# A change to a kernel

A Trainium2 kernel in raw Bass. Each change is traced through the code before it is run; then its result is given, and at the end why.

## The inputs

From the reference program:

~~~python
D_MODEL = 1024
BATCH = 1
SEQ = 256
DEPTH = 2
M_HEADS = 4
M_HEAD_DIM = 128
M_WIDTH = M_HEADS * M_HEAD_DIM
M_CHUNK = 128
CONV_WIDTH = 4
A_HEADS = 8
A_HEAD_DIM = 64
A_WIDTH = A_HEADS * A_HEAD_DIM
MOBA_BLOCK = 256
MOBA_TOPK = 3
Q_CHUNK = 16
REL_BUCKETS = 32
REL_MAX_DIST = 1024
D_FF_DENSE = 2816
N_EXPERTS = 8
TOP_K = 2
D_FF_EXPERT = 3584
N_DENSE = (DEPTH + 1) // 2
N_MOE = DEPTH // 2
EPS = 1e-6
IN_SIZES = (M_WIDTH, M_WIDTH, M_WIDTH, M_WIDTH, M_HEADS, M_HEADS, A_WIDTH, A_WIDTH, A_WIDTH, D_MODEL, D_MODEL)
IN_WIDTH = sum(IN_SIZES)
kernel_name = 'hybrid_mlstm_moba_moe_block'
_drawn_inputs = setup_inputs
def setup_inputs(seed: int = 0) -> dict:
    key = jax.random.key(seed)
    ks = jax.random.split(key, 24)
    f32 = jnp.float32
    def w(k, shape, fan_in):
        return jax.random.normal(k, shape, f32) * (fan_in ** -0.5)
    def gain(k, shape):
        return 1.0 + 0.05 * jax.random.normal(k, shape, f32)
    return {
        'x': jax.random.normal(ks[0], (BATCH, SEQ, D_MODEL), f32),
        'rel_bias': 0.1 * jax.random.normal(ks[1], (REL_BUCKETS, A_HEADS), f32),
        'mix_norm_g': gain(ks[2], (DEPTH, D_MODEL)),
        'w_in': w(ks[3], (DEPTH, D_MODEL, IN_WIDTH), D_MODEL),
        'conv_w': w(ks[4], (DEPTH, CONV_WIDTH, 2 * M_WIDTH), CONV_WIDTH),
        'conv_b': 0.02 * jax.random.normal(ks[5], (DEPTH, 2 * M_WIDTH), f32),
        'igate_b': 0.1 * jax.random.normal(ks[6], (DEPTH, M_HEADS), f32),
        'fgate_b': 3.0 + 3.0 * jax.random.uniform(ks[7], (DEPTH, M_HEADS), f32),
        'mlstm_norm_g': gain(ks[8], (DEPTH, M_WIDTH)),
        'q_norm_g': gain(ks[9], (DEPTH, A_HEAD_DIM)),
        'k_norm_g': gain(ks[10], (DEPTH, A_HEAD_DIM)),
        'w_branch_a': w(ks[11], (DEPTH, M_WIDTH, D_MODEL), M_WIDTH),
        'w_branch_b': w(ks[12], (DEPTH, A_WIDTH, D_MODEL), A_WIDTH),
        'w_out': w(ks[13], (DEPTH, D_MODEL, D_MODEL), D_MODEL),
        'ffn_norm_g': gain(ks[14], (DEPTH, D_MODEL)),
        'dense_w_gate': w(ks[15], (N_DENSE, D_MODEL, D_FF_DENSE), D_MODEL),
        'dense_w_up': w(ks[16], (N_DENSE, D_MODEL, D_FF_DENSE), D_MODEL),
        'dense_w_down': w(ks[17], (N_DENSE, D_FF_DENSE, D_MODEL), D_FF_DENSE),
        'router_w': w(ks[18], (N_MOE, D_MODEL, N_EXPERTS), D_MODEL),
        'expert_w_gate': w(ks[19], (N_MOE, N_EXPERTS, D_MODEL, D_FF_EXPERT), D_MODEL),
        'expert_w_up': w(ks[20], (N_MOE, N_EXPERTS, D_MODEL, D_FF_EXPERT), D_MODEL),
        'expert_w_down': w(ks[21], (N_MOE, N_EXPERTS, D_FF_EXPERT, D_MODEL), D_FF_EXPERT),
    }
def setup_inputs(seed=0):
    import zlib
    import numpy as np
    out = dict(_drawn_inputs(seed))
    spreads = {}
    factors = {'igate_b': 64.0, 'q_norm_g': 4.535, 'k_norm_g': 3.655}
    for name, (base, spread) in spreads.items():
        noise = np.random.default_rng([zlib.crc32(name.encode()), seed]).standard_normal(out[name].shape)
        drawn = base * np.exp(spread * noise) if base else spread * noise
        out[name] = jnp.asarray(drawn.astype(out[name].dtype))
    for name, factor in factors.items():
        out[name] = (out[name] * factor).astype(out[name].dtype)
    return out
~~~

## The kernel

This version passes the check below. Parts that the changes do not touch are left out, as marked.

~~~python
from contextlib import ExitStack
import concourse.bass as bass
from concourse import mybir
F32 = mybir.dt.float32
F32R = mybir.dt.float32r
I32 = mybir.dt.int32
ALU = mybir.AluOpType
ACT = mybir.ActivationFunctionType
AX = mybir.AxisListType.X
P = 128
D = 1024
KT = D // P
S = 256
A = S // P
# ... lines 15 to 27 left out
AHEAD = 4
COLS = 512
MIX = 60
# ... lines 31 to 47 left out
R_MIXG, R_FFNG, R_CONVW, R_CONVB, R_MNG, R_QG, R_KG = 0, 16, 32, 96, 112, 120, 122
NVEC = 124
BT = 384
def ffn_order(widths):
    order, at = [], 0
# ... lines 53 to 62 left out
def program(nc, x_in, rel_bias, mix_norm_g, w_in, conv_w, conv_b, igate_b, fgate_b, mlstm_norm_g,
# ... lines 64 to 66 left out
    with ExitStack() as ctx:
        def sb(name, shape, dt=F32):
            return ctx.enter_context(nc.sbuf_tensor(name, shape, dt))
        def sem(name):
            return ctx.enter_context(nc.semaphore(name))
# ... lines 72 to 76 left out
        hT_hi = sb("hT_hi", [P, KT, S], F32R)
        hT_lo = sb("hT_lo", [P, KT, S], F32R)
# ... lines 79 to 89 left out
        pick = sb("pick", [P, A, P], F32R)
        table = sb("table", [P, A, 3, JOBS])
        cur = sb("cur", [P, A, 4])
        from_row = sb("from_row", [P, 1], I32)
# ... lines 94 to 102 left out
        def mb(name, shape, dt=F32):
            return mix.enter_context(nc.sbuf_tensor(name, shape, dt))
# ... lines 105 to 114 left out
        def fb(name, shape, dt=F32):
            return ffn.enter_context(nc.sbuf_tensor(name, shape, dt))
# ... lines 117 to 122 left out
        def eb(name, shape, dt=F32):
            return moe.enter_context(nc.sbuf_tensor(name, shape, dt))
# ... lines 125 to 153 left out
        ob = v
# ... lines 155 to 157 left out
        pB = ctx.enter_context(nc.psum_tensor("pB", [P, 4, 512], F32))
# ... lines 159 to 171 left out
        B4, B5, B6, B7 = [pB[:, i, :] for i in range(4)]
# ... lines 173 to 219 left out
        def turns(order):
            at = {}
# ... lines 222 to 231 left out
        def _(sp):
# ... lines 233 to 236 left out
            rows = [(R_FFNG, ffn_norm_g.rearrange("l (k p) -> (l k) p", p=P)),
# ... lines 238 to 247 left out
            def load(u, src, shape):
                if u >= RAW:
                    sp.wait_ge(s["w_lo_done"], 2 * (u - RAW) + 2)
                dst = unit_slot(u).rearrange("p (k n) -> p k n", k=shape)
                sp.dma_start(dst, src).then_inc(w_loaded[u % RAW], 16)
            def k_major(w, u, c0, cols):
                wv = w.rearrange("(k p) n -> p k n", p=P)
                kn = UNIT // cols
                for i in range(w.shape[0] // P // kn):
                    load(u + i, wv[:, kn * i:kn * (i + 1), c0:c0 + cols], kn)
            def first_chunk():
                wv = w_in[0].rearrange("(k p) n -> p k n", p=P)
                for q, landed in enumerate((s["first_landed"], w_loaded[0])):
                    sp.dma_start(raw_slot(q).rearrange("p (k n) -> p k n", k=2),
                                 wv[:, 2 * q:2 * q + 2, Q0:Q0 + COLS]).then_inc(landed, 16)
                load(1, wv[:, 4:8, Q0:Q0 + COLS], 4)
            def n_major(w, u, k0, kn):
                wv = w.rearrange("(k p) n -> p k n", p=P)
                for i in range(kn // 2):
                    load(u + i, wv[:, k0 + 2 * i:k0 + 2 * i + 2, :], 2)
            def halved(w, u, k0):
                wv = w.rearrange("(k p) (h n) -> p h k n", p=P, h=2)
                sp.wait_ge(s["w_lo_done"], 2 * (u - RAW) + 2)
                sp.dma_start(unit_slot(u).rearrange("p (h k n) -> p h k n", h=2, k=2),
                             wv[:, :, k0:k0 + 2, :]).then_inc(w_loaded[u % RAW], 16)
            def dense():
                for kind, c, at, n in dense_order:
# ... lines 275 to 279 left out
                    else:
                        k_major((dense_gate if kind == "gate" else dense_up)[0], u, COLS * c, DENSE_W[c])
            def expert(e, j, first=False):
                gate, up, down = [w[0][bass.ds(e, 1)].rearrange("e (k p) n -> p (e k) n", p=P)
                                  for w in (expert_gate, expert_up, expert_down)]
                for kind, c, at, n in expert_order:
                    for q in range(n):
                        r = at + q
                        if kind == "down":
                            src = down[:, 4 * c + q:4 * c + q + 1, :]
                        else:
                            src = (gate if kind == "gate" else up)[:, 2 * q:2 * q + 2, COLS * c:COLS * (c + 1)]
                        if first and r < 2 * RAW:
                            sp.wait_ge(s["w_lo_done"], EX0 + r - 2 * RAW + 1)
                        elif first and r < RING:
# ... lines 295 to 300 left out
            for layer in range(NL):
                for i, c0 in enumerate(CHUNK_COLS):
# ... lines 303 to 306 left out
                    k_major(w_in[layer], (M0[layer] + 4 * i) // 2, c0, COLS)
                u = (M0[layer] + 4 * NCH) // 2
                for half in range(2):
# ... lines 310 to 317 stand in the diff
            with sp.Fori(1, NE) as e:
                expert(e, e)
# ... lines 320 to 330 left out
        def _(g):
# ... lines 332 to 358 left out
            for n in range(2 * A):
                g.dma_start(result_rows[P * n:P * (n + 1), :].rearrange("p (b c) -> p b c", c=P),
                            zeros[:].unsqueeze(1).broadcast_to([P, D // P, P])).then_inc(s["zeros_stored"], 16)
# ... lines 362 to 366 left out
            def move_rows(j):
                g.wait_ge(s["from_ready"], j + 1)
# ... lines 369 to 373 left out
                g.wait_ge(s["slot_ready"], j + 1)
# ... lines 375 to 393 left out
        tok, tok_spare, slot_spare = ids[:, 0:A], ids[:, 2:2 + A], ids[:, 4:5]
# ... lines 395 to 408 left out
        def _(pe):
            mm = nc.tensor.matmul
            def piece(m, work, j=0, between=None):
                pe.wait_ge(s["w_lo_done"], piece_count(m, j))
                hi, lo = w_hi[:, m % PARTS, :], w_lo[:, m % PARTS, :]
                for g, (o, (lh, ll), cols, first, swap) in enumerate(work):
                    if between and g == between[0]:
                        between[1]()
                    for n, (l, r) in enumerate(((lh, hi), (lh, lo), (ll, hi))):
                        r = r[:, cols[0]:cols[1]]
                        ins = mm(o, r if swap else l, l if swap else r, start=first and n == 0, stop=True,
                                 skip_group_check=True)
# ... lines 421 to 423 left out
            def chunk_piece(m, q, cols, banks, hi, lo, tiles, j=0, between=None):
                kn = PIECE // cols
                piece(m, [(banks[a][:, 0:cols], left(hi, lo, kn * q + i, a), (cols * i, cols * (i + 1)),
                           q == 0 and i == 0, False) for i in range(kn) for a in range(tiles)], j, between)
# ... lines 428 to 430 left out
            def turn(o, src, first=True):
                return mm(o, src, ident, is_transpose=True, start=first, stop=True, skip_group_check=True)
# ... lines 433 to 439 left out
            mm(B3[:, R_MIXG:R_FFNG], vec_rows[R_MIXG:R_FFNG, :], ident[R_MIXG:R_FFNG, R_MIXG:R_FFNG],
               is_transpose=True, start=True, stop=True, skip_group_check=True).then_inc(s["vec_psum"], 1)
# ... lines 442 to 458 left out
            def narrow(q, wq):
                pe.wait_ge(s["wg_lo_done"], wq)
                for k in range(KT):
                    pe.wait_ge(s["hT_lo_done"], 4 * q + k // 2 + 1)
                    mm(B2[0:16, 0:S], wg[:, k, :], hT_hi[:, k, :], start=(k == 0), stop=True, skip_group_check=True)
                    ins = mm(B2[0:8, 0:S], wg_hi[:, k, :], hT_lo[:, k, :], start=False, stop=True,
                             skip_group_check=True)
# ... lines 466 to 472 left out
            def halves(p4, half):
                return [p4[:, 2 * (1 - half) + a, :] for a in range(A)]
            def mixer(layer):
# ... lines 476 to 479 left out
                def chunks(a, b):
                    for t in range(a, b):
                        i, q = t // 4, t % 4
                        banks = [pA[:, 2 * (i % 2) + n, :] for n in range(2)]
                        if t < 4:
                            pe.wait_ge(s["hT_lo_done"], 8 * layer + t + 1)
                        if q == 0 and i >= 2:
                            pe.wait_ge(s["lin_evac"], NCH * layer + i - 1)
                        if t == 4:
                            pe.wait_ge(s["gate_pre"], layer + 1)
                        if i < 2:
                            piece(m0 + t, [(banks[f // 2][:, S * (f % 2):S * (f % 2 + 1)],
                                            (hT_hi[:, 2 * q + k, :], hT_lo[:, 2 * q + k, :]),
                                            (COLS * k + P * f, COLS * k + P * (f + 1)),
                                            q == 0 and k == 0 and f % 2 == 0, True)
                                           for k in range(2) for f in range(4)])
                        else:
                            chunk_piece(m0 + t, q, COLS, banks, hT_hi, hT_lo, A)
                at = 1 if layer else 3
# ... lines 499 to 507 left out
                if layer == 0:
                    pe.wait_ge(s["in_vec"], 16 * 4)
                    pe.wait_ge(s["in_qk"], 16 * 4)
                    turn(B4[:, 0:P], vec_rows).then_inc(s["vec_psum"], 1)
                    pe.wait_ge(s["in_cst"], 16)
                    pe.wait_ge(s["in_bias"], 16 * 7)
                    mm(B6[0:AH, 0:BT], rb_sb, hot_sb, start=True, stop=True).then_inc(s["brow_psum"], 1)
                pe.wait_ge(s["lf_ready"], layer + 1)
                mm(B5[:, 0:8], block_of(TRIU), LF, start=True, stop=True).then_inc(s["cum_psum"], 1)
# ... lines 517 to 527 left out
                mm(B7[:, 0:8], block_of(LAST), ST0, start=True, stop=True).then_inc(s["mulast_psum"], 1)
                chunks(9, 19)
                pe.wait_ge(s["qk_ready"], layer + 1)
                for a in range(A):
                    for h in range(MH):
                        tok = slice(P * a, P * (a + 1))
# ... lines 534 to 547 left out
                for h in range(MH):
                    mm(B6[:, P * h:P * (h + 1)], kw[:, h, :], v[:, 0, MD * h:MD * (h + 1)], start=(h == 0), stop=True,
                       skip_group_check=True)
# ... lines 551 to 585 left out
                def logits(pair):
                    if pair == 0:
                        pe.wait_ge(s["qaT_ready"], 2 * layer + 2)
                    else:
                        pe.wait_ge(s["L_ready"], AH * layer + 2 * pair)
                    for i in range(2):
                        lanes = slice(AD * i, AD * (i + 1))
                        mm(pB[:, i, 0:P], qaT[lanes, pair, 0:P], kaT[lanes, pair, 0:P], start=True, stop=True,
                           skip_group_check=True)
                    for i in range(2):
                        lanes = slice(AD * i, AD * (i + 1))
                        mm(pB[:, i, P:P + S], qaT[lanes, pair, P:S], kaT[lanes, pair, :], start=False, stop=True,
                           skip_group_check=True).then_inc(s["lg_psum"], 1)
                def turn_probs(h):
# ... lines 600 to 603 left out
                    for b in range(3):
                        ins = turn(B6[:, P * b:P * (b + 1)], L[h % 2][:, P * b:P * (b + 1)], b == 0)
                    ins.then_inc(s["PT_psum"], 1)
                def weigh(h):
                    n = AH * layer + h
                    pe.wait_ge(s["PT_ready"], n + 1)
                    if h == 4:
                        pe.wait_ge(s["o_evac"], 2 * layer + 1)
                    pt = PT[h % 2]
                    o = bank_as(B7, A, 4, AD)
                    vh = slice(AD * h, AD * (h + 1))
                    mm(o[:, 0, h % 4, :], pt[:, 0:P], av[:, 0, vh], start=(h % 4 == 0), stop=True, skip_group_check=True)
                    mm(o[:, 1, h % 4, :], pt[:, P:2 * P], av[:, 0, vh], start=False, stop=True, skip_group_check=True)
# ... lines 617 to 642 stand in the diff
                    for b in range(2):
                        for i in range(2):
                            for a in range(A):
                                k = 4 * half + 2 * b + i
                                ins = turn(pA[:, 2 * half + b, S * i + P * a:S * i + P * (a + 1)],
                                           ga[:, a, P * k:P * (k + 1)], i == 0 and a == 0)
                        ins.then_inc(s["yT_psum"], 1)
# ... lines 650 to 669 stand in the diff
            ta = turns(dense_order)
            for kind, c, at, n in dense_order:
                if kind == "gate" and c:
# ... lines 673 to 678 left out
                for q in range(n):
                    m = DN0 + at + q
                    if kind == "down" and c == len(DENSE_W) - 1:
                        piece(m, [(halves(pB, q)[a], left(aT_hi[:, c % 2], aT_lo[:, c % 2], i, a),
                                   (COLS * i, COLS * (i + 1)), False, False) for i in range(2) for a in range(A)])
                    elif kind == "down":
                        row_piece(m, q, c == 0 and q == 0, [[halves(pB, h)[a] for h in range(2)] for a in range(A)],
                                  aT_hi[:, c % 2], aT_lo[:, c % 2], A)
                    else:
                        if kind == "gate" and c == 0:
                            pe.wait_ge(s["hT_lo_done"], 4 + q + 1)
                        banks = [pA[:, (0 if kind == "gate" else 2) + a, :] for a in range(A)]
                        chunk_piece(m, q, DENSE_W[c], banks, hT_hi, hT_lo, A)
                    for cc, pos in ta.items():
                        if pos == at + q:
                            pe.wait_ge(s["act_done"], cc + 1)
                            for b in range(2):
                                for i in range(2 if DENSE_W[cc] == COLS else 1):
                                    for a in range(A):
                                        k = (2 * b + i) if DENSE_W[cc] == COLS else b
# ... lines 699 to 712 left out
            for a in range(A):
                ins = mm(B5[:, 16:24], block_of(ONES), sel[:, a, :], start=False, stop=True, skip_group_check=True)
# ... lines 715 to 719 left out
            def gather(j):
                pe.wait_ge(s["pick_ready"], j + 1)
                for b in range(2):
                    o = bank_as(pB[:, 1 + b, :], 4, P)
                    for i in range(4):
                        k = 4 * b + i
                        for n, (a, src) in enumerate(((0, g_hi), (1, g_hi), (0, g_lo), (1, g_lo))):
                            ins = mm(o[:, i, :], src[:, a, P * k:P * (k + 1)], pick[:, a, :],
                                     start=(i == 0 and n == 0), stop=True, skip_group_check=True)
                    ins.then_inc(s["gather_psum"], 1)
            def gather_rows(j):
                pe.wait_ge(s["rows_gathered"], 16 * j)
                for b in range(2):
                    for i in range(4):
                        k = 4 * b + i
                        ins = turn(pB[:, 1 + b, P * i:P * (i + 1)], xg_rows[:, P * k:P * (k + 1)], i == 0)
                    ins.then_inc(s["gather_psum"], 1)
            def last_piece(m, q, half, j):
                pe.wait_ge(s["w_lo_done"], piece_count(m, j))
                c = (NCX - 1) % 2
                cols = slice(512 * half, 512 * (half + 1))
                for l, r in ((ex_hi, w_hi), (ex_hi, w_lo), (ex_lo, w_hi)):
# ... lines 742 to 762 stand in the diff
                for a in range(A):
                    o = pA[:, a, :] if half else pB[:, 1 + a, :]
                    for n, src in enumerate((hT_hi, hT_lo)):
                        ins = mm(bank_as(o, 4, P), spread[:, a, :], y_half(src, half), start=(n == 0), stop=(n == 1))
                    ins.then_inc(s["scatter_psum"], 1)
            def job(j, first=False, last=False):
                for kind, c, at, n in expert_order:
                    if kind == "gate":
# ... lines 771 to 773 left out
                    if kind == "down":
                        pe.wait_ge(s["aT_lo_done"], T0 + NCX * j + c + 1)
                        if c == 0 and not first:
                            pe.wait_ge(s["y_rows_done"], 2 * j)
                    if last and c == NCX - 1 and kind == "down":
                        for half in range(2):
                            for q in range(n):
                                last_piece(EX0 + at + q, q, half, j)
                        continue
                    for q in range(n):
                        m = EX0 + at + q
                        if kind == "gate" and c == 0 and q % 2 == 0:
# ... lines 786 to 788 left out
                        else:
                            chunk_piece(m, q, COLS, [B0 if kind == "gate" else B1], hT_hi, hT_lo, 1, j=j)
                        for cc, pos in te.items():
                            if pos == at + q:
                                pe.wait_ge(s["act_done"], D0 + NCX * j + cc + 1)
                                pe.wait_ge(s["aT_lo_done"], T0 + NCX * j + cc)
# ... lines 795 to 802 stand in the diff
                            gather_rows(j + 1)
                if last:
# ... lines 805 to 808 left out
            job(0, first=True)
# ... lines 810 to 812 left out
            job(middle + 1, last=True)
        @block.scalar
        def _(eng):
# ... lines 816 to 822 left out
            cap = [EX0 + FFE + AHEAD]
            def split_to(m_end, j=0):
                while nxt[0] < min(m_end, cap[0]):
                    m = nxt[0]
                    wait_loaded(eng, m, j)
                    if m >= PARTS:
                        eng.wait_ge(s["w_used"], piece_count(m - PARTS, j))
                    f(w_hi[:, m % PARTS, :], raw_slot(m),
                      ACT.Copy).then_inc(s["w_hi_done"], 1)
                    nxt[0] += 1
            def after(m, j=0):
                split_to(m + 1 + AHEAD, j)
                eng.wait_ge(s["w_used"], piece_count(m, j))
# ... lines 836 to 874 left out
            def mixer(layer):
# ... lines 876 to 909 left out
                for a in range(A):
                    eng.wait_ge(s["sT_psum"], A * layer + a + 1)
                    f(sT[:, a], bank_as(pB[:, a, :], MH, P), ACT.Copy).then_inc(s["sT_ready"], 1)
# ... lines 913 to 916 left out
                f(caug[:, :, MD], B7[:, 0:MH], ACT.Copy).then_inc(s["c_ready"], 1)
# ... lines 918 to 932 left out
                split_to(m0 + 29 + AHEAD)
                def gate(i):
                    after(m0 + 4 * i + 3)
                    i2 = i - 7
                    dst = ga if i2 < 2 else gb
                    f(dst[:, :, 512 * (i2 % 2):512 * (i2 % 2 + 1)], pA[:, 2 * (i % 2):2 * (i % 2) + 2, :],
                      ACT.Sigmoid).then_inc(s["lin_evac"], 1)
                for b in range(2):
                    eng.wait_ge(s["haT_psum"], 2 * layer + b + 1)
                    for i in range(2):
                        h = 2 * b + i
                        ins = f(haT_hi[:, h, :], pB[:, 2 + b, S * i:S * (i + 1)], ACT.Copy,
                                scale=col(R_MNG + MH * layer + h))
                    ins.then_inc(s["haT_hi_done"], 1)
                gate(7)
                split_to(m0 + 32 + AHEAD)
                for w, (dst, row) in enumerate(((qaT, R_QG), (kaT, R_KG))):
                    eng.wait_ge(s["qaT_psum"], 2 * layer + w + 1)
                    f(dst, pB[:, 2 * w:2 * w + 2, :].rearrange("p b (t c) -> p (b t) c", t=2), ACT.Copy,
                      scale=col(row + layer)).then_inc(s["qaT_ready"], 1)
                split_to(m0 + 35 + AHEAD)
                for h in range(AH):
# ... lines 955 to 957 left out
                        ins = f(L[h % 2][:, c0:c1], L[h % 2][:, c0:c1], ACT.Exp, bias=MX[:, 2 * h + t:2 * h + t + 1],
                                accum_out=SUMS[:, 2 * h + t:2 * h + t + 1])
# ... lines 960 to 984 stand in the diff
            eng.wait_ge(s["vec_zero"], 1)
            eng.dma_start(vec_rows[R_MIXG:R_FFNG, :], mix_norm_g.rearrange("l (k p) -> (l k) p", p=P))\
# ... lines 987 to 993 left out
            for t in range(FFD):
                for c, w in enumerate(DENSE_W):
                    if t == en["gate", c]:
                        after(DN0 + t)
# ... lines 998 to 1000 left out
                    if t == ta[c]:
                        after(DN0 + t)
                        for b in range(2):
                            eng.wait_ge(s["aT_psum"], 2 * c + b + 1)
                            k = w // COLS + 1
                            f(aT_hi[:, c % 2, k * b:k * (b + 1), :], bank_as(pA[:, 2 + b, :], k, S),
                              ACT.Copy).then_inc(s["aT_hi_done"], 1)
            split_to(DN0 + FFD + AHEAD)
            for half in range(2):
                after(DN0 + FFD - 2 + half)
# ... lines 1011 to 1023 left out
            def gathered(j):
                for b in range(2):
                    eng.wait_ge(s["gather_psum"], 2 * j + b + 1)
                    for i in range(4):
                        k = 4 * b + i
                        ins = f(hT_hi[:, k, 0:P], pB[:, 1 + b, P * i:P * (i + 1)], ACT.Copy,
                                scale=col(R_FFNG + KT + k))
                    ins.then_inc(s["xg_hi_done"], 1)
            def output_hi():
                for half in range(2):
                    eng.wait_ge(s["half_used"], 4 * half + 4)
                    f(y_half(hT_hi, half), bank_as(pA[:, 2 + half, :], 4, P), ACT.Copy,
                      scale=gslot).then_inc(s["y_hi_done"], 1)
            def output_rows(j, first):
                eng.wait_ge(s["slot_ready"], j + 1)
                if not first:
# ... lines 1040 to 1043 left out
            def job(j, first=False, last=False):
                if last:
                    cap[0] = EX0 + FFE
                for t in range(FFE):
                    for c in range(NCX):
                        if t == ee["gate", c]:
                            after(EX0 + t, j)
                            eng.wait_ge(s["act_done"], D0 + NCX * j + c)
                            f(ex_sg[:], B0, ACT.Silu).then_inc(s["silu_done"], 1)
                        if t == te[c]:
                            after(EX0 + t, j)
                            eng.wait_ge(s["aT_psum"], T0 + NCX * j + c + 1)
                            f(ex_hi[:, c % 2], bank_as(B4, 4, P), ACT.Copy).then_inc(s["aT_hi_done"], 1)
# ... lines 1057 to 1063 stand in the diff
                        after(EX0 + t, j)
                        gathered(j + 1)
                if not last:
                    after(EX0 + FFE - 1, j)
                    nxt[0] -= FFE
                    output_rows(j, first)
# ... lines 1070 to 1074 left out
            job(0, first=True)
# ... lines 1076 to 1078 left out
            job(middle + 1, last=True)
        @block.vector
        def _(eng):
# ... lines 1082 to 1088 left out
            cap = [EX0 + FFE + AHEAD]
            def split_to(m_end, j=0):
                while nxt[0] < min(m_end, cap[0]):
                    m = nxt[0]
                    eng.wait_ge(s["w_hi_done"], piece_count(m, j))
                    tt(w_lo[:, m % PARTS, :], raw_slot(m),
                       w_hi[:, m % PARTS, :].bitcast(F32), ALU.subtract).then_inc(s["w_lo_done"], 1)
                    nxt[0] += 1
            def after(m, j=0):
                split_to(m + 1 + AHEAD, j)
                eng.wait_ge(s["w_used"], piece_count(m, j))
# ... lines 1100 to 1120 left out
            def mixer(layer):
# ... lines 1122 to 1197 left out
                for a in range(A):
# ... lines 1199 to 1217 left out
                    if a == 0:
                        link(ins)
                        split_to(m0 + 26 + AHEAD)
                ins.then_inc(s["cell_ss"], 1)
                split_to(m0 + 27 + AHEAD)
# ... lines 1223 to 1225 left out
                tt(sov, sov, CRMS.unsqueeze(2).broadcast_to([P, A * MH, MD]), ALU.mult).then_inc(s["ha_ready"], 1)
# ... lines 1227 to 1229 left out
                split_to(m0 + 29 + AHEAD)
                for b in range(2):
                    eng.wait_ge(s["haT_hi_done"], 2 * layer + b + 1)
                    for i in range(2):
                        h = 2 * b + i
                        ins = stt(haT_lo[:, h, :], pB[:, 2 + b, S * i:S * (i + 1)], col(R_MNG + MH * layer + h),
# ... lines 1236 to 1238 left out
                link(nc.vector.reciprocal(QRMS, QRMS))
                qkh = aqk[:].rearrange("p w a (h d) -> p (w a h) d", h=AH)
                tt(qkh, qkh, QRMS.unsqueeze(2).broadcast_to([P, 4 * AH, AD]), ALU.mult).then_inc(s["qkn_ready"], 1)
# ... lines 1242 to 1248 stand in the diff
                    o, l = pB[:, h % 2, :], L[h % 2]
                    if n == 0:
                        eng.wait_ge(s["toep_loaded"], 16)
# ... lines 1252 to 1254 left out
                    nc.vector.tensor_reduce(MX[:, 2 * h:2 * h + 1], l[:, 0:P], AX, ALU.max)
                    link(nc.vector.tensor_reduce(MX[:, 2 * h + 1:2 * h + 2], l[:, P:P + S], AX, ALU.max))
                    ts(MX[:, 2 * h:2 * h + 2], MX[:, 2 * h:2 * h + 2], -1.0, None, ALU.mult).then_inc(s["L_ready"], 1)
# ... lines 1258 to 1264 stand in the diff
                        o4 = bank_as(B7, A, 4, AD)
                        for a in range(A):
                            r = sums.rearrange("p (h a) -> p a h", a=A)[:, a, :].unsqueeze(2).broadcast_to([P, 4, AD])
# ... lines 1268 to 1274 stand in the diff
                       obT_hi[:, 2 * b:2 * b + 2, :].bitcast(F32), ALU.subtract).then_inc(s["obT_lo_done"], 1)
                eng.wait_ge(s["lin_evac"], NCH * (layer + 1))
                def part(t, a, half):
                    return t[:, a, 512 * half:512 * (half + 1)]
                for half in range(2):
                    after(m0 + 45 + 2 * half)
                    for a in range(A):
                        ins = tt(part(ga, a, half), halves(pA, half)[a], part(ga, a, half), ALU.mult)
                link(ins)
                after(m0 + 49)
                for a in range(A):
                    link(tt(part(gb, a, 0), halves(pB, 0)[a], part(gb, a, 0), ALU.mult))
                    ins = tt(part(ga, a, 0), part(ga, a, 0), part(gb, a, 0), ALU.add)
                ins.then_inc(s["y_ready"], 1)
                for b in range(4):
                    if b == 2:
                        eng.wait_ge(s["w_used"], piece_count(m0 + 51, 0))
                        for a in range(A):
# ... lines 1293 to 1305 stand in the diff
            def add_banks(half):
                for a in range(A):
                    y = x[:, a, 512 * half:512 * (half + 1)]
                    tt(y, halves(pB, half)[a], y, ALU.add).then_inc(s["x_ready"], 1)
# ... lines 1310 to 1316 left out
            for t in range(FFD):
                for c, w in enumerate(DENSE_W):
                    if t == en["up", c]:
                        after(DN0 + t)
# ... lines 1321 to 1326 left out
                    if t == ta[c]:
                        after(DN0 + t)
                        for b in range(2):
                            k = w // COLS + 1
# ... lines 1331 to 1394 left out
            def choose(j):
                hj = sm(104, JOBS)
                prod = sm(120, 3 * A * JOBS).rearrange("p (a e) -> p a e", e=JOBS)
                hw = hj.unsqueeze(1).broadcast_to([P, 3 * A, JOBS])
# ... lines 1399 to 1406 left out
                lk(nc.vector.tensor_reduce(cur[:, :, 0:3], prod.rearrange("p (a i) e -> p a i e", a=A), AX, ALU.add))
                assert ch[0] == CHOOSE
                for a in range(A):
                    ins = ts(pick[:, a, :], cst[:, IOTA, :], cur[:, a, 0:1], None, ALU.is_equal)
                ins.then_inc(s["pick_ready"], 1)
            def choose_first():
                for a in range(A):
# ... lines 1414 to 1419 stand in the diff
            NCX, D0 = len(EXPERT_W), len(DENSE_W)
            T0 = 2 * D0
            def gathered(j):
                for b in range(2):
                    eng.wait_ge(s["xg_hi_done"], 2 * j + b + 1)
                    for i in range(4):
                        k = 4 * b + i
                        ins = stt(hT_lo[:, k, 0:P], pB[:, 1 + b, P * i:P * (i + 1)], col(R_FFNG + KT + k),
                                  hT_hi[:, k, 0:P].bitcast(F32), ALU.mult, ALU.subtract)
                    ins.then_inc(s["xg_lo_done"], 1)
            def output_lo():
                for half in range(2):
                    eng.wait_ge(s["y_hi_done"], half + 1)
                    stt(y_half(hT_lo, half), bank_as(pA[:, 2 + half, :], 4, P), gslot,
                        y_half(hT_hi, half).bitcast(F32), ALU.mult, ALU.subtract).then_inc(s["y_lo_done"], 1)
            def add_half(half):
                for a in range(A):
                    eng.wait_ge(s["scatter_psum"], 2 * half + a + 1)
                    y = x[:, a, 512 * half:512 * (half + 1)]
                    tt(y, pA[:, a, :] if half else pB[:, 1 + a, :], y, ALU.add).then_inc(s["added"], 1)
# ... lines 1440 to 1442 left out
            def job(j, first=False, last=False):
                if last:
                    cap[0] = EX0 + FFE
                for t in range(FFE):
                    for c in range(NCX):
                        if t == ee["up", c]:
                            after(EX0 + t, j)
# ... lines 1450 to 1452 left out
                        if t == te[c]:
                            after(EX0 + t, j)
                            eng.wait_ge(s["aT_hi_done"], T0 + NCX * j + c + 1)
                            tt(ex_lo[:, c % 2], bank_as(B4, 4, P), ex_hi[:, c % 2].bitcast(F32),
# ... lines 1457 to 1475 stand in the diff
                    if t == 75 and not last:
                        after(EX0 + t, j)
                        gathered(j + 1)
                if not last:
                    after(EX0 + FFE - 1, j)
# ... lines 1481 to 1483 left out
                if last:
# ... lines 1485 to 1488 left out
            split_to(EX0 + AHEAD)
            gathered(0)
            job(0, first=True)
# ... lines 1492 to 1494 left out
            job(middle + 1, last=True)
# ... lines 1496 to 1539 left out
~~~

## The check

Each version is built for the chip and then run in the instruction-level simulator with its race detector on. The run must end, and the outputs must be finite and agree with the reference within bounds. A version can fail by a data race, a semaphore race, a deadlock, NaN or inf, wrong values, a read of memory that it has not written, or a refusal by the build. The simulator fills memory that was never written with NaN and refuses most reads of bytes that still belong to an earlier tile.

## Change 1, to the kernel above

~~~diff
--- before.py
+++ after.py
@@ -310,8 +310,10 @@
                     k_major(w_branch_a[layer], u + half, COLS * half, COLS)
                 for half in range(2):
                     k_major(w_branch_b[layer], u + 2 + half, COLS * half, COLS)
-                for half in range(2):
-                    k_major(w_out[layer], u + 4 + 2 * half, COLS * half, COLS)
+                wv = w_out[layer].rearrange("(k p) n -> p k n", p=P)
+                for i in range(2):
+                    for half in range(2):
+                        load(u + 4 + 2 * i + half, wv[:, 4 * i:4 * i + 4, COLS * half:COLS * (half + 1)], 4)
                 if layer == 0:
                     dense()
             expert(0, 0, first=True)
@@ -617,26 +619,26 @@
                     mm(o[:, 1, h % 4, :], pt[:, 2 * P:3 * P], av[:, 1, vh], start=False, stop=True,
                        skip_group_check=True).then_inc(s["o_psum"], 1)
                 logits(0)
-                chunks(34, 35)
+                chunks(34, 36)
                 for pair in range(AH // 2):
                     h = 2 * pair
                     turn_probs(h)
-                    chunks(35 + h, 36 + h)
+                    chunks(36 + h, 37 + h)
                     turn_probs(h + 1)
                     if pair + 1 < AH // 2:
                         logits(pair + 1)
                     weigh(h)
-                    chunks(36 + h, 37 + h)
+                    chunks(37 + h, 38 + h)
                     weigh(h + 1)
-                chunks(43, 44)
-                pe.wait_ge(s["o_evac"], 2 * layer + 2)
-                for b in range(2):
-                    for i in range(2):
-                        for a in range(A):
-                            t = 2 * b + i
-                            ins = turn(pB[:, b, S * i + P * a:S * i + P * (a + 1)], ob[:, a, P * t:P * (t + 1)],
-                                       i == 0 and a == 0)
-                    ins.then_inc(s["obT_psum"], 1)
+                def turn_ob():
+                    pe.wait_ge(s["o_evac"], 2 * layer + 2)
+                    for b in range(2):
+                        for i in range(2):
+                            for a in range(A):
+                                n = 2 * b + i
+                                ins = turn(pB[:, b, S * i + P * a:S * i + P * (a + 1)], ob[:, a, P * n:P * (n + 1)],
+                                           i == 0 and a == 0)
+                        ins.then_inc(s["obT_psum"], 1)
                 t = 44
                 def turn_y(half):
                     pe.wait_ge(s["y_ready"], 2 * layer + half + 1)
@@ -650,20 +652,22 @@
                 for n, (hi, lo, p4, done) in enumerate(((haT_hi, haT_lo, pA, "haT_lo_done"),
                                                         (obT_hi, obT_lo, pB, "obT_lo_done"))):
                     pe.wait_ge(s[done], 2 * layer + 2)
+                    turn_between = {(0, 0, 1): (2, turn_ob), (1, 1, 1): (2, lambda: turn_y(0))}
                     for half in range(2):
                         if n == 0:
                             pe.wait_ge(s["lin_evac"], NCH * layer + NCH - 1 + half)
                         for q in range(2):
                             chunk_piece(m0 + t, q, COLS, halves(p4, half), hi, lo, A,
-                                        between=(2, lambda: turn_y(0)) if (n, half, q) == (1, 1, 1) else None)
+                                        between=turn_between.get((n, half, q)))
                             t += 1
-                for half in range(2):
-                    for q in range(4):
-                        if half == 0:
-                            pe.wait_ge(s["h_parts"], 4 * layer + q + 1)
-                        chunk_piece(m0 + t, q, COLS, halves(pB, half), hT_hi, hT_lo, A,
-                                    between=(1, lambda: turn_y(1)) if (half, q) == (0, 1) else None)
-                        t += 1
+                for pair in range(2):
+                    for half in range(2):
+                        for q in (2 * pair, 2 * pair + 1):
+                            if half == 0:
+                                pe.wait_ge(s["h_parts"], 4 * layer + q + 1)
+                            chunk_piece(m0 + t, q, COLS, halves(pB, half), hT_hi, hT_lo, A,
+                                        between=(1, lambda: turn_y(1)) if (half, q) == (1, 0) else None)
+                            t += 1
             one_col = one[:]
             mixer(0)
             normed_turns(1)
@@ -742,21 +746,23 @@
                     ins = mm(pA[:, 2 + half, :], l[:, c, q, :], r[:, m % PARTS, cols], start=False, stop=True,
                              skip_group_check=True)
                 ins.then_inc(s["half_used"], 1)
-            def slots(j, rows):
-                pe.wait_ge(s["first_cur"], 1)
-                pe.wait_ge(s["pick_ready"], j + 1)
-                if not rows:
+            def slots(rows):
+                if rows:
+                    pe.wait_ge(s["first_cur"], 1)
                     for a in range(A):
-                        turn(B7[:, P * a:P * (a + 1)], pick[:, a, :].bitcast(F32), a == 0)
-                for a in range(A):
-                    ins = mm(B7[:, S:S + 2], pick[:, a, :].bitcast(F32), cur[:, a, 1:3], start=(rows and a == 0),
-                             stop=True, skip_group_check=True)
+                        ins = slot_row(a)
+                else:
+                    for a in range(A):
+                        ins = turn(B7[:, P * a:P * (a + 1)], pick[:, a, :].bitcast(F32), a == 0)
                 ins.then_inc(s["slot_psum"], 1)
+            def slot_row(a):
+                return mm(B7[:, S:S + 3], pick[:, a, :].bitcast(F32), cur[:, a, 1:4], start=(a == 0),
+                          stop=True, skip_group_check=True)
             def next_rows(j):
                 pe.wait_ge(s["pick_ready"], j + 1)
-                for a in range(A):
-                    ins = mm(B7[:, S + 4:S + 5], pick[:, a, :].bitcast(F32), tok[:, a:a + 1], start=(a == 0),
-                             stop=True, skip_group_check=True)
+                pe.wait_ge(s["slot_ready"], j)
+                for a in range(A):
+                    ins = slot_row(a)
                 ins.then_inc(s["from_psum"], 1)
             def scatter(half):
                 pe.wait_ge(s["y_lo_done"], half + 1)
@@ -795,8 +801,8 @@
                                 for k in range(4):
                                     ins = turn(B4[:, P * k:P * (k + 1)], ex_act[:, P * k:P * (k + 1)], k == 0)
                                 ins.then_inc(s["aT_psum"], 1)
-                        if at + q == 14:
-                            slots(j, not last)
+                        if at + q == 14 and (first or last):
+                            slots(first)
                         if at + q == 30 and not last:
                             next_rows(j + 1)
                         if at + q == 71 and not last:
@@ -960,25 +966,25 @@
                     ins.then_inc(s["P_ready"], 1)
                     if h == 3:
                         gate(8)
-                    split_to(m0 + 36 + h + AHEAD)
+                    split_to(m0 + 37 + h + AHEAD)
                     eng.wait_ge(s["PT_psum"], n + 1)
                     if h >= 2:
                         eng.wait_ge(s["o_psum"], n - 1)
                     f(PT[h % 2], B6[:, 0:384], ACT.Copy).then_inc(s["PT_ready"], 1)
                 gate(9)
+                gate(10)
+                split_to(m0 + 45 + AHEAD)
                 for b in range(2):
-                    split_to(m0 + 43 + AHEAD)
                     eng.wait_ge(s["obT_psum"], 2 * layer + b + 1)
                     f(obT_hi[:, 2 * b:2 * b + 2, :], bank_as(pB[:, b, :], 2, S), ACT.Copy).then_inc(s["obT_hi_done"], 1)
-                gate(10)
                 split_to(m0 + 52 + AHEAD)
                 for b in range(4):
                     if b == 2:
-                        split_to(m0 + 54 + AHEAD)
+                        split_to(m0 + 55 + AHEAD)
                     eng.wait_ge(s["yT_psum"], 4 * layer + b + 1)
                     f(hT_hi[:, 2 * b:2 * b + 2, :], bank_as(pA[:, b, :], 2, S), ACT.Copy).then_inc(s["yT_hi"], 1)
                 narrow_hi(layer + 1, f"in_wg{layer + 1}")
-                after(m0 + MIX - 4)
+                after(m0 + MIX - 3)
                 rms_half(2 * layer + 1, 0)
                 after(m0 + MIX - 1)
                 rms_half(2 * layer + 1, 1)
@@ -1057,7 +1063,7 @@
                     if t == 14:
                         split_to(EX0 + t + 1 + AHEAD, j)
                         if last:
-                            eng.wait_ge(s["slot_psum"], j + 1)
+                            eng.wait_ge(s["slot_psum"], 2)
                             f(spread[:], bank_as(B7, A, P), ACT.Copy)
                             f(gslot, B7[:, S:S + 1], ACT.Copy).then_inc(s["slot_ready"], 1)
                     if t == 75 and not last:
@@ -1242,7 +1248,7 @@
                 split_to(m0 + 35 + AHEAD)
                 for h in range(AH):
                     n = AH * layer + h
-                    split_to(m0 + min(35 + max(h - 1, 0), 42) + AHEAD)
+                    split_to(m0 + min(36 + max(h - 1, 0), 43) + AHEAD)
                     eng.wait_ge(s["lg_psum"], n + 2 - h % 2)
                     if h >= 2:
                         eng.wait_ge(s["PT_psum"], n - 1)
@@ -1258,7 +1264,7 @@
                     if h == 5 or h == 7:
                         q = h // 6
                         if q:
-                            split_to(m0 + 42 + AHEAD)
+                            split_to(m0 + 43 + AHEAD)
                         eng.wait_ge(s["o_psum"], AH * layer + 4 * q + 4)
                         sums = SUMS[:, 8 * q:8 * q + 8]
                         link(nc.vector.reciprocal(sums, sums))
@@ -1268,7 +1274,7 @@
                             dst = ob[:, a, 4 * AD * q:4 * AD * (q + 1)].rearrange("p (h d) -> p h d", h=4)
                             ins = tt(dst, o4[:, a], r, ALU.mult)
                         ins.then_inc(s["o_evac"], 1)
-                split_to(m0 + 43 + AHEAD)
+                split_to(m0 + 45 + AHEAD)
                 for b in range(2):
                     eng.wait_ge(s["obT_hi_done"], 2 * layer + b + 1)
                     tt(obT_lo[:, 2 * b:2 * b + 2, :], bank_as(pB[:, b, :], 2, S),
@@ -1293,13 +1299,13 @@
                             link(tt(part(gb, a, 1), halves(pB, 1)[a], part(gb, a, 1), ALU.mult))
                             ins = tt(part(ga, a, 1), part(ga, a, 1), part(gb, a, 1), ALU.add)
                         ins.then_inc(s["y_ready"], 1)
-                        split_to(m0 + 54 + AHEAD)
+                        split_to(m0 + 55 + AHEAD)
                     eng.wait_ge(s["yT_hi"], 4 * layer + b + 1)
                     tt(hT_lo[:, 2 * b:2 * b + 2, :], bank_as(pA[:, b, :], 2, S),
                        hT_hi[:, 2 * b:2 * b + 2, :].bitcast(F32), ALU.subtract).then_inc(s["h_parts"], 1)
                 narrow_lo(layer + 1)
                 for half in range(2):
-                    after(m0 + MIX - 5 + 4 * half)
+                    after(m0 + MIX - 3 + 2 * half)
                     add_banks(half)
             def halves(p4, half):
                 return [p4[:, 2 * (1 - half) + a, :] for a in range(A)]
@@ -1414,6 +1420,7 @@
                     ins = ts(pick[:, a, :], cst[:, IOTA, :], keys[:, a, 0:1], None, ALU.is_equal)
                 ins.then_inc(s["pick_ready"], 1)
                 gate_table()
+                nc.vector.tensor_copy(cur[:, :, 3:4], tok.unsqueeze(2))
                 ins = nc.vector.tensor_copy(cur[:, :, 0:3], table[:, :, :, 0])
                 ins.then_inc(s["first_cur"], 1)
             te, ee = turns(expert_order), ends(expert_order)
@@ -1457,19 +1464,19 @@
                                ALU.subtract).then_inc(s["aT_lo_done"], 1)
                     if t == 16 and not last:
                         split_to(EX0 + t + 1 + AHEAD, j)
-                        eng.wait_ge(s["slot_psum"], j + 1)
-                        if not first:
+                        if first:
+                            eng.wait_ge(s["slot_psum"], 1)
+                        else:
                             eng.wait_ge(s["rows_stored"], 16 * j)
                         nc.vector.tensor_copy(gslot, B7[:, S:S + 1])
                         tt(to_row[:], B7[:, S + 1:S + 2], slot_spare, ALU.add).then_inc(s["slot_ready"], 1)
                     if t == 20 and not last:
                         after(EX0 + t, j)
-                        eng.wait_ge(s["slot_psum"], j + 1)
                         choose(j + 1)
                     if t == 32 and not last:
                         split_to(EX0 + t + 1 + AHEAD, j)
                         eng.wait_ge(s["from_psum"], j + 1)
-                        nc.vector.tensor_copy(from_row[:], B7[:, S + 4:S + 5]).then_inc(s["from_ready"], 1)
+                        nc.vector.tensor_copy(from_row[:], B7[:, S + 2:S + 3]).then_inc(s["from_ready"], 1)
                     if last and t in (30, 36, 42, 48):
                         split_to(EX0 + t + 1 + AHEAD, j)
                         add_rows(t // 6 - 5)
~~~

### Trace

1. Hunks in order.
 - Sync loads: `w_out` units become k-outer, column-half inner, four k-tiles by 512 columns each.
 - PE attention: chunk pieces shift by one (34..36 before the pairs, the last ends at 44). `turn_ob` moves into the branch A pieces and writes pB banks 0 and 1 (B4, B5).
 - PE output projection: order is pair, half, q; `turn_y(1)` moves to (half, q) == (1, 0).
 - PE MoE: `slots(rows)` runs for the first and last job only; `slot_row` writes B7[:, S:S+3]; `next_rows` adds a wait on `slot_ready`.
 - Scalar: split bounds, `gate(10)` before obT, `after(m0+57)`, slot_psum 2.
 - Vector: split bounds, `add_banks` positions, `cur[:, :, 3:4]` copy, slot reads without slot_psum in middle jobs, from_row from column S+2.

2. Weight layout. Old: units u+4..u+7 were (half 0, k 0-3), (half 0, k 4-7), (half 1, k 0-3), (half 1, k 4-7). New: `load(u + 4 + 2 * i + half, wv[:, 4*i:4*i+4, ...])` gives (k 0-3, h0), (k 0-3, h1), (k 4-7, h0), (k 4-7, h1). PE pieces are two per unit: pair 0 half 0 q 0,1 use m0+52,53; half 1 q 0,1 use 54,55; pair 1 half 0 q 2,3 use 56,57; half 1 use 58,59. With kn = 2 k-tiles per piece, q 0,1 are k 0-3. The data match. `load` for u+4..7 runs in ascending unit order, so the RAW waits keep their order.

3. PE piece count. Before the pairs, `chunks(34, 36)` issues 34 and 35. Pair 0 issues 36 and 37; pair 3 (h = 6) issues 42 and 43. `t = 44` follows, so no piece is missing or doubled. Each chunk i spans 4i..4i+3: gate 8 is 32..35, gate 9 is 36..39, gate 10 is 40..43.

4. Can gate waits deadlock the attention? `chunks` waits `lin_evac >= NCH*layer + i - 1` at q == 0. At piece 36, i = 9, the need is 8 evacuations, chunks 0..7. `gate(7)` precedes qaT on scalar. Piece 36 now follows `turn_probs(0)`, as before. Piece 40: i = 10 needs 9, so gate 8, which scalar issues after P_ready of h = 3. Piece 40 is now `chunks(36 + h, ...)` with h = 4, between turn_probs(4) and turn_probs(5). Turn_probs(4) needs P_ready 5, which scalar passes after gate(8). Gate 8 itself needs piece 35 used, issued before the pairs. This closes.

5. Does split-ahead supply those pieces? Scalar after h splits to below m0+37+h+4. At h = 0, it then waits PT_psum(0), from turn_probs(0), which follows piece 35. Before it, scalar has split below m0+39, and adds up to m0+41, waiting `w_used` of m - PARTS. PARTS is not printed. In the old text, before PT_psum(0) scalar split 40 - PARTS pieces with PE having issued 34; now 41 - PARTS is compared with 35 issued. The distance is identical. Later h: PE has issued one piece more everywhere and scalar asks one more, so equality holds.

6. Vector at h splits below m0 + min(36+max(h-1,0),43)+4, again one more than before. At h = 0 it needs w_hi of m0+39, which scalar splits only in its h = 0 step after P_ready, if P_ready needs L_ready from vector. Scalar's bound before the loop is `split_to(m0 + 35 + AHEAD)`, below 39; vector now asks for below m0 + 36 + 4 = m0+40, thus piece m0+39. Are there scalar splits in between?

7. Correction check of old values: the old vector bound at h = 0 was 35+4 = 39, equal to scalar's 39. The new bound is 40. Vector waits `w_hi_done >= piece_count(m0+39, 0)`. Scalar's loop at h = 0 sits in lines 955-957 (left out) and then `ACT.Exp` with `bias=MX`, which needs the vector's `L_ready` for h = 0. Vector's `split_to` for h = 0 comes before its `lg_psum` wait and before `L_ready`. Scalar issues `w_hi` of m0+39 only in `split_to(m0 + 37 + h + AHEAD)` after the Exp. The diff context around `split_to(m0 + 35 + AHEAD)` on scalar shows no change.

8. Could the left-out scalar code have split further? Scalar's `gate(i)` calls `after(m0 + 4*i + 3)`, which splits to m0+4i+4+4. Before the loop only `gate(7)` runs: m0+31, bound 36. Then `split_to(m0+32+AHEAD)` 36 and `split_to(m0+35+AHEAD)` 39, so m0+38 is the last. Lines 955-957 precede the Exp inside the two-part loop; they hold the `L_ready` wait and the header of the loop over t, since `c0:c1` and t need a header. A split there would be capped by nothing printed, so it cannot be excluded by quotation, but three lines are just enough for the `n =` line, the wait and the `for`.

9. Does the Exp really follow vector's h = 0 work? It reads `L[0]` and `MX`, and `MX` is written by vector's reduce and by `ts(MX...).then_inc(s["L_ready"], 1)`. A wait for them must exist, or else the passing kernel raced. So scalar stands at L_ready 1, with 38 as the last split piece, and vector stands at `w_hi_done` for m0+39. Neither moves. In the old text at h = 1 vector asked for 35+0+4 = 39 again, and at h = 2 for 40, while scalar after h = 0 had given 40: h = 2's L_ready is reached with scalar's h = 0 split. The old scheme therefore kept the vector no farther than scalar; now h = 0 is one beyond.

10. Is the `w_hi_done` value reachable by other increments? `piece_count(m, 0)` numbers pieces in order and each is one increment; scalar's m0+39 is the only one that reaches it. The printed `split_to` guard `nxt[0] < min(m_end, cap[0])` does not limit m0+39, since cap is EX0+FFE+4. Layer 0 meets it first.

11. obT: `turn_ob` sits at g = 2 of piece 45, after `piece` waits w_lo_done of 45. Scalar and vector both split below 49 first, and `gate(10)` needs piece 43 used, so the branch A wait on `lin_evac` needs gate 9 for half 0 and gate 10 for half 1. Both fit. Write of B4/B5 waits `o_evac`, which follows all L reads by vector in order.

12. Output projection: `turn_y(1)` at piece m0+54, g = 1, writes pA banks 2 and 3 and needs y_ready 2, which vector gives after w_used of 51. Halves(pB, 1) is banks 0 and 1; its first overwrite in piece 54 is g = 0, before `turn_y(1)` has waited `y_ready` 2. Vector reads halves(pB, 1) for gb just before that y_ready. Is g = 0 unguarded? `piece` waits w_lo_done of m0+54; vector's split before b == 2 was below m0+56 or more by `after(m0+49)`: 54, so m0+53 is the last, and m0+54 is split only in `split_to(m0 + 55 + AHEAD)` after `y_ready`. Vector order closes that.

13. MoE: `next_rows(j+1)` waits slot_ready j+1, given at t = 16, ahead of from_psum at t = 32. `cur[:, :, 3:4]` is written before `first_cur`. `slot_row` for the next job fills S..S+2, read at t = 16 after from_psum of the previous job; `slots(False)` gives the second slot_psum. The columns agree: gate, row, token.

14. Weighing: the fault met first is in layer 0's attention at h = 0. Vector waits for high piece m0+39 while scalar, having split only through m0+38, waits for the vector's L_ready. It holds on every schedule unless left-out lines split further. The forecast is a deadlock, with the unseen lines 955-957 as the residual doubt.

Verdict before the run: it deadlocks (chance of passing: 16 in 100).

### Result

The version deadlocked.

~~~text
DeadlockException: Deadlock detected!
simulate(): machine quiescent with 16 timeline(s) still parked — deadlock:
  Core 0: DVE waits for ACT, ACT waits for DVE.
  The program has branches, so an instruction said to be still to come may never run.
  Core 0: DVE is stuck at I-10275 (TensorTensor, kernel.py:1100): w_hi_done (Sem127) is 39 and must be >= 40. ACT I-7842 (Activation, kernel.py:836) would add 1, but comes 3 instructions after I-7838, where ACT is stuck; 398 more instructions would add to it.
  Core 0: ACT is stuck at I-7838 (Activation, kernel.py:964): L_ready (Sem200) is 0 and must be >= 1. DVE I-10284 (TensorScalarPtr, kernel.py:1263) would add 1, but comes 6 instructions after I-10275, where DVE is 
~~~

## Trying a fix

Steps 7 and 9 found it: DVE, with `w_hi_done` 39, needs 40 for piece 39; ACT waits for `L_ready` 1, which DVE would add. The cut message ends in DVE's line. Raising ACT's pre-loop bound supplies that piece and keeps the shift by one.

~~~diff
--- before.py
+++ after.py
@@ -957,5 +957,5 @@
                     f(dst, pB[:, 2 * w:2 * w + 2, :].rearrange("p b (t c) -> p (b t) c", t=2), ACT.Copy,
                       scale=col(row + layer)).then_inc(s["qaT_ready"], 1)
-                split_to(m0 + 35 + AHEAD)
+                split_to(m0 + 36 + AHEAD)
                 for h in range(AH):
                     n = AH * layer + h
~~~

ACT now makes high piece 39 before it waits for `L_ready`. Its slot needs piece 39 - PARTS used; PE can issue 34 and 35 before any probabilities, so a PARTS of five or more suffices. Later vector bounds stay within those of ACT, and piece 39 shares its load unit with 38. The unseen PARTS and a fault hidden in the expert part remain risks, but both look small. Chance of passing: 86 in 100.

The patched version passed the check.

The run confirms that piece 39 in time frees both queues; the patched version was not run on a chip. The patch cures the fault and gives up no part of the change: ACT only makes piece 39 before its first head. By the printed bounds, keeping DVE's first bound at 35 would also have broken this cycle. In the cause, "ends in DVE's line" is false: the last line is headed "ACT is stuck at I-7838".

## Why change 1 failed

The deciding rule comes from the code and the message: two in-order queues deadlock when each is stuck ahead of the instruction that the other one's wait needs. The Trainium skill's page on debugging hangs lists unsatisfiable semaphore waits as a cause, and its TensorE page calls ACT and DVE strict FIFO, so a chip would hang too; not run. Before the change, equal first bounds on the two queues protected these lines.

The trace in hindsight. The forecast was right. Steps 6, 7 and 9 decided it, and the run bears them out.

In step 4, "Piece 36 now follows `turn_probs(0)`, as before" holds only as a loose order: earlier the piece right after `turn_probs(0)` was 35, and 36 came after `weigh(0)`. Its finding stands. Step 5 is false in "scalar split 40 - PARTS pieces": it split the pieces below 40, and the last of them needed piece 39 - PARTS used. Step 7 is false in "The diff context around `split_to(m0 + 35 + AHEAD)` on scalar": no hunk of change 1 reaches that line, which is why it is unchanged. Step 12 is false in "below m0+56 or more": `after(m0+49)` gives 49 + 1 + 4 = 54, as the same sentence then says.

Step 8 weighed left-out lines without settling them, and step 9 inferred the `L_ready` wait. The first run settles both: ACT is stuck on `L_ready` with no further split made.

To carry over. When pieces are shifted and look-ahead bounds raised on two engines, compare the consumer's bound with the producer's last bound before each cross wait, the first loop trip included; a bound left unraised before the loop can close a cycle.
